# A change to a kernel

A Trainium2 kernel in Tile. Each change is traced through the code before it is run; then its result is given, and at the end why.

## The inputs

From the reference program:

~~~python
D_MODEL = 1024
BATCH = 1
SEQ = 1024
DEPTH = 1
CHUNK = 64
PLE_DIM = 256
N_MIXERS = 3
LN_EPS = 1e-5
DEEPNORM_ALPHA = (2 * DEPTH) ** 0.25
DEEPNORM_BETA = (8 * DEPTH) ** -0.25
A_HEADS = 4
A_DK = D_MODEL // 8
A_DV = D_MODEL // 4
A_CONV = 4
B_HEADS = 4
B_DK = D_MODEL // 8
B_DV = D_MODEL // 4
B_RANK = 16
B_TAU = 16.0
C_EXPAND = 128
C_HEADS = D_MODEL // C_EXPAND
C_DV = D_MODEL // C_HEADS
N_EXPERTS = 16
N_GROUPS = 4
EXPERTS_PER_GROUP = N_EXPERTS // N_GROUPS
TOP_K = 2
D_EXPERT = D_MODEL // 2
N_A = (DEPTH + N_MIXERS - 1) // N_MIXERS
N_B = (DEPTH + N_MIXERS - 2) // N_MIXERS
N_C = DEPTH // N_MIXERS
A_PROJ = 2 * A_HEADS * A_DK + 2 * A_HEADS * A_DV + 2 * A_HEADS
B_PROJ = 2 * B_HEADS * B_DK + 2 * B_HEADS * B_DV + B_RANK
C_PROJ = 2 * C_HEADS * C_EXPAND + 2 * C_HEADS * C_DV
kernel_name = 'hybrid_mlstm_gla_hgrn2_moe_trunk'
~~~

The reference program's inputs, by name, type and shape:

~~~text
x: float32 [1, 1024, 1024]
p: float32 [1, 1, 1024, 256]
ln1_g: float32 [1, 1024]
ln1_b: float32 [1, 1024]
ln2_g: float32 [1, 1024]
ln2_b: float32 [1, 1024]
mlstm_w_in: float32 [1, 1024, 3080]
mlstm_conv: float32 [1, 4, 1024]
mlstm_gate_b: float32 [1, 8]
mlstm_norm_g: float32 [1, 1024]
mlstm_w_out: float32 [1, 1024, 1024]
gla_w_in: float32 [0, 1024, 3088]
gla_w_a2: float32 [0, 16, 512]
gla_b_a: float32 [0, 512]
gla_norm_g: float32 [0, 1024]
gla_w_out: float32 [0, 1024, 1024]
hgrn_w_in: float32 [0, 1024, 4096]
hgrn_lb: float32 [1, 1024]
hgrn_norm_g: float32 [0, 1024]
hgrn_w_out: float32 [0, 1024, 1024]
router_w: float32 [1024, 16]
router_b: float32 [16]
exp_w_gate: float32 [1, 16, 1024, 512]
exp_w_up: float32 [1, 16, 1024, 512]
exp_w_down: float32 [1, 16, 512, 1024]
ple_w_proj: float32 [1, 256, 1024]
ple_w_gate: float32 [1, 1024, 1024]
~~~

## The kernel

This version passes the check below. Parts that the changes do not touch are left out, as marked.

~~~python
import math
from contextlib import ExitStack
from functools import partial
import numpy as np
import concourse.bacc as bacc
import concourse.bass as bass
import concourse.tile as tile
from concourse import mybir
from concourse.bass_utils import run_bass_kernel_spmd
F32 = mybir.dt.float32
F32R = mybir.dt.float32r
BF = mybir.dt.bfloat16
# ... lines 13 to 16 left out
PSUM = bass.MemoryType.PSUM
DRAM = bass.MemoryType.DRAM
T = 1024
D = 1024
NT = T // 128
ND = D // 128
H = 4
DK = 128
DV = 256
NE = 16
DE = 512
NF = DE // 128
PLE = 256
EPS = 1e-5
ALPHA = 2.0 ** 0.25
KSCALE = DK ** -0.5
BIG = 1.0e38
NMINI = 8
OVER = 128 * NE + 64 * NMINI
NOVER = 16
ORDER = [r for p in zip(range(NMINI), range(NMINI, NE)) for r in p] + list(range(NE - NMINI, NMINI))
POOL_SHARE = 4
POOL_PHASE = 0
# ... lines 40 to 48 stand in the diff
PR = 300
PR1 = 200
ZB = 4
IAT = 1
TH = 1
TV = 1
ADG = 1
ZG = (1, 2, 3, 4, 5, 6, 7)
HS, HV, HG = 1024, 1024, 1024
NB = dict(xg=2, xt=2, ht=2, yo=2, e=2)
def trunk(ctx, tc, io, out):
    nc = tc.nc
    V, S, G, PE, SP = nc.vector, nc.scalar, nc.gpsimd, nc.tensor, nc.sync
    def pool(name, bufs=1, **kw):
        return tc.tile_pool(name=name, bufs=bufs, **kw)
    def f32(ap):
        return ap.bitcast(F32)
    CONV = [None]
    MM = []
    def split(hi, lo, src, eng=None):
        n = src.shape[-1]
        part = lambda a, i, w: a[..., i:i + w] if w < n else a
        eng = eng or V
        wh = HS if n == 2048 else n
        wl = (HV if eng is V else HG) if n == 2048 else n
        for i in range(0, n, wh):
            CONV[0] = S.activation(part(hi, i, wh), part(src, i, wh), AF.Copy)
        for i in range(0, n, wl):
            ins = eng.tensor_tensor(part(lo, i, wl), part(src, i, wl), part(f32(hi), i, wl), op=ALU.subtract)
        return ins
    def product(ps, terms, start=True, stop=True):
        n = len(terms)
        for i, (a, b) in enumerate(terms):
            ins = PE.matmul(ps, a, b, start=start and i == 0, stop=stop and i == n - 1)
        MM.append(ins.ins)
    const = ctx.enter_context(pool("const"))
    dram = ctx.enter_context(tc.tile_pool(name="dram", bufs=1, space=DRAM))
# ... lines 86 to 88 left out
    x1_d = dram.tile([T, D], F32, name="x1_d")
# ... lines 90 to 92 left out
    identr = const.tile([128, 128], F32R, name="identr")
# ... lines 94 to 99 left out
    slot = rt.tile([128, 2, NT], I32, name="slot")
# ... lines 101 to 110 left out
    slots1 = rt.tile([128, 192], BF, name="slots1")
    tokid = rt.tile([128, NT, 2], BF, name="tokid")
    pcol = rt.tile([128, 1], F32, name="pcol")
    trb = rt.tile([128, 2, 128], BF, name="trb")
    rb = rt.tile([128, NE], F32, name="rb")
    LG = rt.tile([128, NT, NE], F32, name="LG")
# ... lines 117 to 120 left out
    AB = rt.tile([128, NE, NT], BF, name="AB")
    RS = rt.tile([128, NE, NT], BF, name="RS")
    def routing_constants(p):
        s192 = p.tile([128, 1056], F32, name="s192", tag="wr", bufs=3)[:, :192]
        tk0 = p.tile([128, 1056], F32, name="tk0", tag="wr", bufs=3)[:, :2 * NT].rearrange("p (c i) -> p c i", c=NT)
        S.dma_start(c16, io["c16"].to_broadcast([128, 3, NE]))
        S.dma_start(pcol, io["pcol"])
        S.dma_start(s192, io["s192"].to_broadcast([128, 192]))
        S.dma_start(tk0, io["tokid"])
        S.dma_start(rb, io["rb"].to_broadcast([128, NE]))
# ... lines 131 to 137 left out
    pw = ExitStack()
    with ExitStack() as pa:
        xpool = pa.enter_context(pool("xT"))
        wpool = pa.enter_context(pool("wA"))
        pmm = pa.enter_context(pool("pmm", bufs=3, space=PSUM))
        pr = ExitStack()
        rp = pr.enter_context(pool("rec", bufs=2, side="right"))
        psm = pr.enter_context(pool("psm", bufs=2, space=PSUM, side="right"))
        pnu = pr.enter_context(pool("pnu", bufs=2, space=PSUM, side="right"))
        puu = pr.enter_context(pool("puu", bufs=1, space=PSUM, side="right"))
# ... lines 148 to 150 left out
        XH = [xpool.tile([128, ND, 512], F32R, name=f"xh{i}") for i in range(2)]
        XL = [xpool.tile([128, ND, 512], F32R, name=f"xl{i}") for i in range(2)]
        def load_x(half, k2):
            raw = rp.tile([128, T], F32, name="xr", tag="qk", bufs=4)
# ... lines 155 to 157 left out
        def load_w(src, n):
            raw = wpool.tile([128, 1056], F32, name="wr", tag="wr", bufs=3)[:, :n]
            SP.dma_start(raw, src)
            hi = wpool.tile([128, 1056], F32R, name="wh", tag="wh", bufs=4)[:, :n]
            lo = wpool.tile([128, 1056], F32R, name="wl", tag="wl", bufs=4)[:, :n]
            split(hi, lo, raw)
            return hi, lo
        QK = {}
        def qk_units(*us, first=False):
# ... lines 167 to 171 left out
            for half in range(2):
                ps = {u: pmm.tile([128, 512], F32, name="mm") for u in us}
# ... lines 174 to 193 left out
        def vo_product(ps, w, t):
            half, o = divmod(t, 4)
            for k in range(ND):
                wh, wl = w[k // 4]
                xh = XH[half][:, k, 128 * o:128 * o + 128]
                xl = XL[half][:, k, 128 * o:128 * o + 128]
# ... lines 200 to 203 left out
        def v_unit(h):
            n = 264 if h == 0 else 256
            w = vo_weights(io["wv0"] if h == 0 else io["wv"][h - 1], n)
            for t in range(NT):
                ps = pmm.tile([128, 512], F32, name="mm")
# ... lines 209 to 219 left out
        def o_unit(h, w):
            for t in range(NT):
                ps = pmm.tile([128, 512], F32, name="mm")
                vo_product(ps[:, :256], w, t)
                sg = wpool.tile([128, 256], F32, name="sg", bufs=2)
# ... lines 225 to 230 left out
        def gates():
# ... lines 232 to 242 left out
            mm = rp.tile([H, 3, NT], F32, name="mrow", bufs=1)
            mx = rp.tile([H, NT + 1], F32, name="mst", bufs=1)
            V.memset(mx[:, 0:1], 0.0)
            pt = psm.tile([128, 128], F32, name="sm")
# ... lines 247 to 249 left out
            br = [pmm.tile([128, 512], F32, name="mm") for _ in range(2)]
# ... lines 251 to 262 left out
            wi = rp.tile([128, NT, 128], F32, name="wi", tag="wt", bufs=2)[:H]
# ... lines 264 to 286 left out
        def rec(h):
# ... lines 288 to 296 left out
            q, kk = QK[2 * h], QK[2 * h + 1]
            C = CH = CL = None
            small = lambda name: rp.tile([128, 128], F32R, name=name)
            for c in range(NT):
# ... lines 301 to 308 left out
                ph, pl = small("ph"), small("pl")
                split(ph, pl, P)
                vh, vl = VH[h, c], VL[h, c]
                nu = pnu.tile([128, 258], F32, name="nu")
                if c:
                    qs = rp.tile([128, 128], F32, name="qs")
                    G.tensor_tensor(qs, q[:, cs], wb[:, c], op=ALU.mult)
                    sh, sl = small("sh"), small("sl")
                    split(sh, sl, qs, G)
                    product(nu, [(sh, CH), (sh, CL), (sl, CH)], True, False)
                product(nu, [(ph, vh), (ph, vl), (pl, vh)], c == 0, True)
                nb = rp.tile([128, 256], F32, name="nb", bufs=3)
                S.activation(nb, nu[:, :256], AF.Copy)
                SP.dma_start(num_d[c, :, h], nb)
# ... lines 323 to 328 left out
                PE.transpose(kn, kk[:, cs], ident)
                uh, ul = small("uh"), small("ul")
                sc = wks[:, c, h:h + 1]
                S.activation(uh, kn, AF.Copy, scale=sc)
                V.scalar_tensor_tensor(ul, kn, sc, f32(uh), op0=ALU.mult, op1=ALU.subtract)
                U = puu.tile([128, 258], F32, name="U")
                product(U, [(uh, vh), (uh, vl), (ul, vh)])
# ... lines 336 to 343 left out
                split(CH, CL, C)
        S.dma_start(cm, io["cm"])
        S.dma_start(taps, io["taps"])
        S.dma_start(gbias, io["gbias"].to_broadcast([128, 2 * H]))
        S.dma_start(sel, io["sel"])
        V.tensor_copy(identr, ident)
# ... lines 350 to 352 left out
        V.memset(epsa, EPS / ALPHA ** 2)
# ... lines 354 to 358 left out
        for h in range(H):
            rec(h)
            if h == 1:
                zt = rp.tile([128, T], F32, name="zt", tag="mb", bufs=1)
                G.memset(zt, 0.0)
                for i in range(NOVER):
                    SP.dma_start(y_d[OVER + 128 * i:OVER + 128 * i + 128], zt)
# ... lines 366 to 373 left out
        pr.close()
        wo = pw.enter_context(pool("wout", side="right", reuse_waits="tile"))
        yp = pw.enter_context(pool("yp", side="right", reuse_waits="tile"))
        ptr = ctx.enter_context(pool("ptr2", bufs=3, space=PSUM, side="right", reuse_waits="tile"))
        pix = ctx.enter_context(pool("pix2", bufs=1, space=PSUM, side="right", reuse_waits="tile"))
        routing_constants(wpool)
        ng = wo.tile([128, ND], F32, name="ng")
        S.dma_start(ng, io["ng"])
        rr = wo.tile([128, ND, NE], F32, name="rr")
        lncol = wo.tile([128, 2, ND], F32, name="lncol")
        S.dma_start(rr, io["rw"])
        S.dma_start(lncol, io["lncol"])
# ... lines 386 to 388 left out
        V.tensor_tensor(rd, rd, flo, op=ALU.max)
        V.reciprocal(rd, rd)
        V.tensor_tensor(tmp, rd, rd, op=ALU.mult)
        V.tensor_tensor(tmp, tmp, ssq, op=ALU.mult)
        S.activation(tmp, tmp, AF.Sqrt, bias=epsc, scale=1.0 / DV)
        V.reciprocal(tmp, tmp)
        V.tensor_tensor(hs, rd, tmp, op=ALU.mult)
        WH, WL = [], []
        def load_wout(k):
            raw = wpool.tile([128, 1056], F32, name="wr", tag="wr", bufs=3)[:, :D]
            SP.dma_start(raw, io["wout"][:, k])
            wh = wo.tile([128, D], F32R, name=f"woh{k}")
            wl = wo.tile([128, D], F32R, name=f"wol{k}")
            S.activation(wh, raw, AF.Copy, scale=ng[:, k:k + 1])
            V.scalar_tensor_tensor(wl, raw, ng[:, k:k + 1], f32(wh), op0=ALU.mult, op1=ALU.subtract)
            WH.append(wh)
            WL.append(wl)
        o_unit(2, w2)
        for k in range(ND):
            if k == 2:
# ... lines 409 to 428 stand in the diff
            SP.dma_start(nm, num_d[t])
            SP.dma_start(sg, sig_d[t])
            for h in range(H):
                V.scalar_tensor_tensor(nm[:, h], nm[:, h], hs[:, h, t:t + 1], sg[:, h],
                                       op0=ALU.mult, op1=ALU.mult)
            yh = yp.tile([128, D], F32R, name="yh")
            yl = yp.tile([128, D], F32R, name="yl")
# ... lines 436 to 442 stand in the diff
        return rawp.tile([128, 2048], F32, name="wraw")
    pmm = ctx.enter_context(pool("pmm2", bufs=4, space=PSUM, reuse_waits="tile"))
    HOME = {}
    def mt(shape, dt, name, tag=None, **kw):
        return HOME[tag or name].tile(shape, dt, name=name, tag=tag or name, **{"bufs": 2, **kw})
    def home(p, names):
        HOME.update({n: p for n in names.split()})
    pieces = [0]
    PIECES = {}
    def new_piece(kind):
        p = PIECES[kind]
        p.append(p.pop(0))
        lo = p[-1].tile([128, 2048], F32R, name="wlo")
        return p[-1].tile([128, 2048], F32R, name="whi"), lo
    def split_piece(raw, shape, into, eng=None):
        hi, lo = new_piece(into) if isinstance(into, int) else into
        pieces[0] += 1
        split(hi, lo, raw, eng or (G if pieces[0] % 4 == 0 else V))
        a, b = shape
        return (hi.rearrange("p (a b) -> p a b", a=a), lo.rearrange("p (a b) -> p a b", a=a))
    QUEUE, clock = [], [0]
    def queue_piece(raw, shape, kind):
        hi, lo = new_piece(kind)
        pieces[0] += 1
        eng = G if pieces[0] % 4 == 0 else V
        left = [2]
        def chunk(c):
            S.activation(hi[:, c], raw[:, c], AF.Copy)
            eng.tensor_tensor(lo[:, c], raw[:, c], f32(hi)[:, c], op=ALU.subtract)
            left[0] -= 1
        for i in range(2):
            QUEUE.append(partial(chunk, slice(1024 * i, 1024 * i + 1024)))
        a, b = shape
        return (hi.rearrange("p (a b) -> p a b", a=a), lo.rearrange("p (a b) -> p a b", a=a), left)
# ... lines 477 to 484 left out
    def load_part(fetch, m, eng=None):
        res = []
        for half in range(2):
            shape = (4, 512) if m < 2 else (2, D)
            if fetch is None:
                res.append(split_piece(RAW[m, half], shape, m, eng and eng[half]))
            else:
                raw = new_raw()
                fetch(raw, m, half)
                res.append(queue_piece(raw, shape, m))
        return res
    def find_tokens(e, parts, nt=NT, p=None, pi=None):
        pi = pi or pix.tile([128, 512], F32, name="pi")
        new = p.tile if p else mt
        idx = [new([128, 1], I32, name="idx", bufs=3) for _ in parts]
        idf = new([128, 2, 2], F32, name="idf", bufs=1)
        for j, (a, b) in enumerate(parts):
            for c in range(nt):
                PE.matmul(pi[:b - a, 2 * j:2 * j + 2], e[:, c, a:b], tokid[:, c], start=c == 0, stop=c == nt - 1)
        for j, (a, b) in enumerate(parts):
            V.tensor_copy(idf[:b - a, j], pi[:b - a, 2 * j:2 * j + 2])
            V.tensor_tensor(idx[j][:b - a], idf[:b - a, j, 0:1], idf[:b - a, j, 1:2], op=ALU.add)
        return idx
    def gather_x(idx, n, rows=T):
        xg = mt([128, D], F32, name="xg")
        GATH[0] = G.indirect_dma_start(out=xg[:n], out_offset=None, in_=x1_d[:rows],
                                       in_offset=bass.IndirectOffsetOnAxis(ap=idx[:n, :1], axis=0))
        return xg, n
    def cut(xg, n):
        xh = mt([128, D], F32R, name="xh", bufs=1)
        xl = mt([128, D], F32R, name="xl", bufs=1)
        LAST[0] = split(xh[:n], xl[:n], xg[:n])
        return xh, xl
    def tr_full(res, hi, lo, nk, name):
        both = nk == NF and mt([128, 2, nk, 128], F32R, name=name)
        for i, src in enumerate((hi, lo)):
            dst = both[:, i] if both else mt([128, nk, 128], F32R, name=f"{name}{i}")
            res.append(dst)
            for q in range(nk // 4):
                pt = ptr.tile([128, 4, 128], F32R, name="tr")
                for k in range(4):
                    kk = 4 * q + k
                    PE.transpose(pt[:, k], src[:, 128 * kk:128 * kk + 128], identr)
                with tc.high_priority(offset=200):
                    if i == 0:
                        CONV[0] = S.activation(dst[:, 4 * q:4 * q + 4], f32(pt), AF.Copy)
                    else:
                        LAST[0] = V.tensor_copy(dst[:, 4 * q:4 * q + 4], f32(pt))
                yield
    def tr_mini(res, hi, lo, nk, name):
        dst = mt([128, nk, 128], F32R, name=name, bufs=1)
        res.append(dst)
        for q in range(nk // 4):
            pt = ptr.tile([128, 4, 128], F32R, name="tr")
            for k in range(4):
                kk = 4 * q + k
                for i, src in enumerate((hi, lo)):
# ... lines 542 to 547 left out
    def first_full(res, x, w):
        ps = pmm.tile([128, 512], F32, name="mm")
        res.append(ps)
        xh, xl = x
# ... lines 552 to 556 left out
    def first_mini(res, x, w, name):
        ps = pmm.tile([128, 512], F32, name="mm")
        for k in range(ND):
            wh, wl = use(w[k // 4])
            product(ps, [(x[0][:, k], wh[:, k % 4]), (x[0][:, k], wl[:, k % 4])], k == 0, k == ND - 1)
            if k == ND - 1:
                dst = mt([64, DE], F32, name=name, bufs=1)
# ... lines 564 to 566 left out
    def part(f, *a):
        res = []
        return res, f(res, *a)
    def run(chain, n=NT * NE, also=None, first=0, every=1):
        for i, _ in zip(range(n), chain):
            tick()
            if also and i >= first and (i - first) % every == 0:
                next(also, None)
        if also:
            for _ in also:
                pass
    def now(chain):
        for _ in chain:
            pass
# ... lines 581 to 584 left out
    def silu(g, n):
        sg = mt([128, DE], F32, name="sg", bufs=1)
# ... lines 587 to 591 left out
    def halves(sg, n):
        hb = mt([128, 2, DE], F32R, name="hh", bufs=1)
        hh, hl = hb[:, 0], hb[:, 1]
        split(hh[:n], hl[:n], sg[:n])
        return hh, hl
    def full_out(h, w, dst):
        hh, hl = h
        yo = mt([128, D], F32, name="yo")
        for n in range(2):
            ps = pmm.tile([128, 512], F32, name="mm")
            ns = slice(512 * n, 512 * n + 512)
            for k in range(NF):
                wh, wl = use(w[k // 2])
                product(ps, [(hh[:, k], wh[:, k % 2, ns]), (hh[:, k], wl[:, k % 2, ns]),
                             (hl[:, k], wh[:, k % 2, ns])], k == 0, k == NF - 1)
                if k == NF - 1:
                    S.activation(yo[:, ns], ps, AF.Copy)
                    if n:
                        dst(yo)
                yield
    def mini_out(h, w, dst):
        yo = mt([128, D], F32, name="yo")
        for n in range(2):
            ps = pmm.tile([128, 512], F32, name="mm")
            ns = slice(512 * n, 512 * n + 512)
            for k in range(NF):
                wh, wl = use(w[k // 2])
                product(ps, [(h[0][:, k], wh[:, k % 2, ns]), (h[0][:, k], wl[:, k % 2, ns])],
                        k == 0, k == NF - 1)
                if k == NF - 1:
                    fold(ps, yo[:64, ns])
                    if n:
                        dst(yo)
                yield
    LAST, GATH = [None], [None]
    FETCH, IDX, X, XM, WG, WU, WD, EM = ({} for _ in range(8))
    mini = lambda i: ORDER[i] < NMINI
    def fetcher(r):
        if r == 0:
            FETCH[0] = lambda raw, m, half: SP.dma_start(raw, W3[m][0, half])
            return
        ev = SP.value_load(rid[0:1, ORDER[r]:ORDER[r] + 1], min_val=0, max_val=NE - 1)
        def fetch(raw, m, half):
            SP.dma_start(raw, W3[m][bass.ds(ev, 1), half].rearrange("o p f -> (o p) f"))
        FETCH[r] = fetch
    def mark(r):
        width = 192 if mini(r) else 128
        v = val[:, ORDER[r]]
        e = mt([128, NT, 192], BF, name="e")
# ... lines 641 to 643 left out
    def locate(r):
        idx = find_tokens(EM[r], [(0, 128), (128, 192)] if mini(r) else [(0, 128)])
        X[r] = gather_x(idx[0], 128)
        if mini(r):
            XM[r] = gather_x(idx[1], 64)
    def cut_rows(r):
        X[r] = cut(*X[r])
    def cut_mini(r):
        XM[r] = cut(*XM[r])
    def turn(r):
        parts, X[r] = X[r], []
        return tr_full(X[r], *parts, ND, "xt")
    def turn_mini(r):
        parts, XM[r] = XM[r], []
        return tr_mini(XM[r], *parts, ND, "xm")
    def extra_piece(src, kind):
        raw = new_raw()
        SP.dma_start(raw, src)
        return queue_piece(raw, (2, D), kind)
    def embed(ts):
        for t in ts:
            if t % 2 == 0:
                pbuf = new_raw().rearrange("p (a d) -> p a d", a=2)
            PP.append(pbuf[:, t % 2])
            for n in range(2):
                ns = slice(512 * n, 512 * n + 512)
                ps = pmm.tile([128, 512], F32, name="mm")
                for k in range(2):
                    ts = slice(128 * t, 128 * t + 128)
                    product(ps, [(pxt[0][:, k, ts], pwt[0][:, k, ns]), (pxt[0][:, k, ts], pwt[1][:, k, ns]),
                                 (pxt[1][:, k, ts], pwt[0][:, k, ns])], k == 0, k == 1)
                S.activation(PP[t][:, ns], ps, AF.Copy)
    PP = []
    pm_, pe_ = ExitStack(), ExitStack()
    with ExitStack() as pb_:
        sp = pb_.enter_context(pool("outs", reuse_waits="tile"))
        op = pb_.enter_context(pool("outp", bufs=2, reuse_waits="tile"))
        RW = sp.tile([128, ND, 2, NE], F32R, name="RW", bufs=1)
        RZ = sp.tile([128, ND, 2, NE], F32R, name="RZ", bufs=1)
        st2 = sp.tile([32, NE], F32, name="st2", bufs=1)
        S.dma_start(st2, io["st2"])
        gr = sp.tile([128, 2, ND, NE], F32, name="gr", bufs=1)
        ones = sp.tile([128, 128], F32, name="ones", bufs=1)
        cs = sp.tile([128, 2, NE], F32, name="cs", bufs=1)
        V.memset(ones, 1.0)
        for i in range(2):
            V.tensor_tensor(gr[:, i], rr, lncol[:, i, :, None].to_broadcast([128, ND, NE]), op=ALU.mult)
        split(RW[:, :, 0], RW[:, :, 1], gr[:, 0])
        V.tensor_copy(RZ[:, :, 0], f32(RW[:, :, 0]))
        V.memset(f32(RZ[:, :, 1]), 0.0)
        V.tensor_reduce(cs, gr.rearrange("p a k e -> p a e k"), axis=AX.X, op=ALU.add)
        pc = pix.tile([128, 512], F32, name="pi")
# ... lines 696 to 716 stand in the diff
            V.reciprocal(mv[:, 2:3], mv[:, 2:3])
            V.scalar_tensor_tensor(mv[:, 3:4], mv[:, 0:1], -1.0, mv[:, 2:3], op0=ALU.mult, op1=ALU.mult)
# ... lines 719 to 728 stand in the diff
            else:
# ... lines 730 to 747 stand in the diff
            tmp_ = lambda *sh: sp.tile([128, *sh], F32, name=f"sel{len(tmps)}_{n}", bufs=1 if n > 1 else 2)
            tmps = []
            def new(*sh):
                t = tmp_(*sh)
                tmps.append(t)
                return t
            over = lambda a, k: a[:, :, None].to_broadcast([128, n, k])
            flat = lambda a: a.rearrange("p c g -> p (c g)")
            lg, sc = LG[:, c0:c1], SC[:, c0:c1]
            bm, sm, sl = new(n), new(n), new(n, NE)
            V.tensor_reduce(bm, lg, axis=AX.X, op=ALU.max)
            tt(sc, lg, over(bm, NE), op=ALU.subtract)
            S.activation(sc, sc, AF.Exp)
            V.tensor_reduce(sm, sc, axis=AX.X, op=ALU.add)
            V.reciprocal(sm, sm)
# ... lines 763 to 779 left out
            def first_max(o, a, k, inv=False):
                V.tensor_reduce(bm, a, axis=AX.X, op=ALU.max)
# ... lines 782 to 786 left out
                    tt(o, o, r, op=ALU.mult)
                V.tensor_reduce(bm, o, axis=AX.X, op=ALU.max)
                if n == 1:
                    V.tensor_scalar(o, o, bm, -BIG if inv else None, op0=ALU.is_lt if inv else ALU.is_equal,
                                    **(dict(op1=ALU.mult) if inv else {}))
                else:
                    tt(o, o, over(bm, k), op=ALU.is_lt if inv else ALU.is_equal)
                    if inv:
                        V.tensor_scalar(o, o, -BIG, None, op0=ALU.mult)
            first_max(t2, t1, 4, True)
            tt(s4, s4, flat(t2)[:, :, None].to_broadcast([128, n * 4, 4]), op=ALU.add)
            first_max(OH[:, 0, c0:c1], sl, NE)
            V.scalar_tensor_tensor(sl, OH[:, 0, c0:c1], -3.0 * BIG, sl, op0=ALU.mult, op1=ALU.add)
            first_max(OH[:, 1, c0:c1], sl, NE)
# ... lines 801 to 808 stand in the diff
            PE.matmul(p[:, :EARLY], trb[:, 1], inc, start=False, stop=True)
            PE.matmul(p[:, 8:9], trb[:, 1], inc[:, EARLY - 1:EARLY], start=True, stop=True)
            v = val0[:, :EARLY]
            V.scalar_tensor_tensor(v, p[:, :EARLY], 128.0, ab, op0=ALU.is_lt, op1=ALU.mult)
            V.scalar_tensor_tensor(v, p[:, :EARLY], 1.0, v, op0=ALU.add, op1=ALU.mult)
# ... lines 814 to 870 stand in the diff
        home(pm_.enter_context(pool("moem", reuse_waits="tile")), "xm hm gs us fold e")
        last = NE - 1
        first_slot = lambda i: 128 * ORDER[i] + 64 * min(ORDER[i], NMINI)
        space = [mt([128, D], F32, name="space", tag=f"xt{i}") for i in range(2)]
        used = [0, 0]
        def carve(*shape):
            n = math.prod(shape)
            j = 0 if used[0] + n <= D else 1
            v = space[j][:, used[j]:used[j] + n]
            used[j] += n
            assert used[j] <= D
            if len(shape) > 1:
                names = "abc"[:len(shape)]
                v = v.rearrange(f"p ({' '.join(names)}) -> p {' '.join(names)}", **dict(zip(names, shape)))
# ... lines 885 to 891 left out
        def fetch(r, m):
            return load_part(FETCH[r], m)
        def out_full(r, h):
            b0 = first_slot(r)
            return full_out(h, WD[r], lambda yo: SP.dma_start(y_d[b0:b0 + 128], yo))
        def out_mini(r, h):
            b0 = first_slot(r) + 128
            return mini_out(h, WD[r], lambda yo: SP.dma_start(y_d[b0:b0 + 64], yo[:64]))
        WU[0] = load_part(None, 1, eng=[dict(V=V, G=G)[c] for c in EU])
        g, chain = part(first_full, X[0], WG[0])
        now(chain)
        WD[0] = fetch(0, 2)
        incl = mt([128, 2 * D], BF, name="incl", tag="xg")[:, :NE * NT].rearrange("p (e c) -> p e c", e=NE)
        V.tensor_tensor_scan(flat(incl), flat(RS), flat(AB), 0.0, op0=ALU.mult, op1=ALU.add)
        pp = pmm.tile([128, 512], F32, name="mm")
        cntp, prefp = pp[:, NT * NE:NT * NE + NE], pp[:, :NT * NE]
        PE.matmul(prefp, trb[:, 0], flat(AB), start=True, stop=False)
        PE.matmul(prefp, trb[:, 1], flat(incl), start=False, stop=True)
        PE.matmul(cntp, trb[:, 1], incl[:, :, NT - 1], start=True, stop=True)
        prefs = carve(NE, NT)
        pref = prefs.rearrange("p e c -> p c e")
        cnt, key, rank, cap, base, ob, idr, exc, osl, dlt, zero16 = (r1() for _ in range(11))
# ... lines 914 to 916 left out
        V.tensor_scalar(prefs[:, 0, EARLY:], prefs[:, 0, EARLY:], skip, None, op0=ALU.subtract)
        V.scalar_tensor_tensor(val0, prefs[:, 0], 192.0, AB[:, 0], op0=ALU.is_lt, op1=ALU.mult)
        V.scalar_tensor_tensor(val0, prefs[:, 0], 1.0, val0, op0=ALU.add, op1=ALU.mult)
        with tc.high_priority(offset=PRE):
            eb = mt([128, NT, 64], BF, name="eb", tag="ht")
            for c in range(NT):
                V.tensor_scalar(eb[:, c], slots1[:, 128:192], val0[:, c:c + 1], None, op0=ALU.is_equal)
            XM[0] = gather_x(find_tokens(eb, [(0, 64)])[0], 64)
        V.scalar_tensor_tensor(key, cntp, 16.0, keyb, op0=ALU.mult, op1=ALU.add)
# ... lines 926 to 928 left out
        V.tensor_reduce(rank, big, axis=AX.X, op=ALU.add)
        V.tensor_scalar(cap, rank, float(NMINI), 64.0, op0=ALU.is_lt, op1=ALU.mult)
        tt(big2, cols(rank), rows(io16), op=ALU.is_equal)
        V.tensor_scalar(cap, cap, 128.0, None, op0=ALU.add)
# ... lines 933 to 935 left out
        V.tensor_reduce(idr, big2, axis=AX.X, op=ALU.add)
        V.scalar_tensor_tensor(v1, pref, 1.0, fit, op0=ALU.add, op1=ALU.mult)
# ... lines 938 to 944 left out
        V.tensor_reduce(rk, qk, axis=AX.X, op=ALU.add)
        V.tensor_reduce(va, pk, axis=AX.X, op=ALU.add)
# ... lines 947 to 953 left out
        V.tensor_scalar(base, rank, float(NMINI), 64.0, op0=ALU.min, op1=ALU.mult)
        V.scalar_tensor_tensor(base, rank, 128.0, base, op0=ALU.mult, op1=ALU.add)
# ... lines 956 to 961 left out
        V.tensor_reduce(ob, ob8, axis=AX.X, op=ALU.add)
        V.memset(zero16, 0.0)
        V.tensor_tensor_scan(oend, ob, zero16, 0.0, op0=ALU.add, op1=ALU.add)
        tt(obase, oend, ob, op=ALU.subtract)
        V.tensor_copy(trips, oend[:, NE - 1:NE])
        V.scalar_tensor_tensor(osl, obase, 128.0, cap, op0=ALU.mult, op1=ALU.subtract)
        V.tensor_scalar(osl, osl, float(OVER), None, op0=ALU.add)
# ... lines 969 to 972 left out
        tt(smat, smat, fit, op=ALU.add)
        for k in range(2):
            tt(qk[:, k], OH[:, k], smat, op=ALU.mult)
        V.tensor_reduce(slf, qk, axis=AX.X, op=ALU.add)
        V.tensor_copy(slot, slf)
        for k in range(2):
            tt(qk[:, k], OH[:, k], SC, op=ALU.mult)
        V.tensor_reduce(wtk, qk, axis=AX.X, op=ALU.add)
        wsum = carve(NT)
        tt(wsum, wtk[:, 0], wtk[:, 1], op=ALU.add)
        V.tensor_scalar(wsum, wsum, ALPHA, None, op0=ALU.mult)
        V.reciprocal(wsum, wsum)
        tt(wtk, wtk, wsum[:, None, :].to_broadcast([128, 2, NT]), op=ALU.mult)
        V.memset(cur, 0.0)
# ... lines 987 to 993 stand in the diff
        u, chain = part(first_full, X[0], WU[0])
        run(chain)
        hf = halves(gated(sg, u[0], 128), 128)
        cut_mini(0)
        chain = turn_mini(0)
        now(chain)
        gm, chain = part(first_mini, XM[0], WG[0], "gs")
        run(chain, 4)
        fetcher(1)
        fetcher(2)
        ht, tchain = part(tr_full, *hf, NF, "ht")
        now(tchain)
        run(chain)
        WG[1] = fetch(1, 0)
        chain = out_full(0, ht)
        run(chain, 2)
        locate(1)
        mark(2)
        run(chain)
        sg = silu(gm[0], 64)
        um, chain = part(first_mini, XM[0], WU[0], "us")
        run(chain, 4)
        cut_rows(1)
        run(chain)
        WU[1] = fetch(1, 1)
        sg = gated(sg, um[0], 64)
        now(turn(1))
        hm = halves(sg, 64)
# ... lines 1022 to 1024 left out
        g, chain = part(first_full, X[1], WG[1])
        run(chain, 5)
        hmt, c2 = part(tr_mini, *hm, NF, "hm")
        now(c2)
        run(chain)
        sg = silu(g[0], 128)
        WG[2] = fetch(2, 0)
        run(out_mini(0, hmt))
        WD[1] = fetch(1, 2)
        for r in range(1, NE):
            if r + 2 < NE:
                fetcher(r + 2)
            u, chain = part(first_full, X[r], WU[r])
            run(chain, 2)
# ... lines 1039 to 1042 left out
            if r == 1:
                run(chain, also=turn(2), first=2)
                cut_mini(2)
            elif r < last and mini(r + 1):
                run(chain, also=turn_mini(r + 1), first=2, every=2)
            else:
                run(chain)
            hf = halves(gated(sg, u[0], 128), 128)
            if mini(r):
                sg = silu(gm[0], 64)
                um, chain = part(first_mini, XM[r], WU[r], "us")
                run(chain)
                sg = gated(sg, um[0], 64)
            if r < last:
                WU[r + 1] = fetch(r + 1, 1)
            else:
                WU[NE] = [extra_piece(io["pgw"][i], 1) for i in range(2)]
            ht, tchain = part(tr_full, *hf, NF, "ht")
            if r < last:
                g, chain = part(first_full, X[r + 1], WG[r + 1])
                if mini(r):
                    run(chain, 4)
                    now(tchain)
                    hm = halves(sg, 64)
                    if r + 2 < NE:
                        cut_rows(r + 2)
                    run(chain)
                elif r == 1:
                    run(chain, also=turn_mini(2), first=4, every=2)
                else:
                    run(chain)
                if r + 2 < NE and not mini(r + 1):
                    WG[r + 2] = fetch(r + 2, 0)
            now(tchain)
            if r < last:
                sg = silu(g[0], 128)
            if r < last and mini(r + 1):
                gm, chain = part(first_mini, XM[r + 1], WG[r + 1], "gs")
                run(chain, 4)
                if r + 2 < NE:
                    cut_rows(r + 2)
                run(chain)
                if r + 2 < NE:
                    WG[r + 2] = fetch(r + 2, 0)
            if r + 1 == last:
                pwt = extra_piece(io["ppw"], 0)
                pxt = extra_piece(io["pt"], 0)
            if r == last:
                raws = [new_raw() for _ in range(2)]
# ... lines 1092 to 1113 left out
        with tc.If(n_over > 0), tc.For_i(0, n_over):
            ohb = mt([128, 2, NE], F32, name="ohb", tag="ohb", bufs=1)
# ... lines 1116 to 1119 left out
            ef = mt([128, 4], F32, name="ef", bufs=1)
            V.tensor_reduce(ef[:, 0:1], ohb[:, 0], axis=AX.X, op=ALU.add)
            wi = mt([128, 4], I32, name="wi", bufs=1)
# ... lines 1123 to 1128 left out
            def fetch(m):
                for half in range(2):
                    G.indirect_dma_start(out=own[half][1], out_offset=None,
                                         in_=W3[m].rearrange("e i p f -> (e i p) f"),
                                         in_offset=bass.IndirectOffsetOnAxis(ap=wi[:, half:half + 1], axis=0))
# ... lines 1134 to 1140 left out
            svb = mt([128, 2, NT], BF, name="svb", bufs=1)
# ... lines 1142 to 1147 left out
            idx = find_tokens(e2[:, 0], [(0, 128)])[0]
# ... lines 1149 to 1157 left out
            ht, chain = part(tr_full, *hf, NF, "ht")
            now(chain)
            hh, hl = ht
            for k in range(NF):
                wh, wl = W[k // 2]
                for n in range(2):
                    ns = slice(512 * n, 512 * n + 512)
                    product(gu[n], [(hh[:, k], wh[:, k % 2, ns]), (hh[:, k], wl[:, k % 2, ns]),
                                    (hl[:, k], wh[:, k % 2, ns])], k == 0, k == NF - 1)
            yo = mt([128, D], F32, name="yo")
# ... lines 1168 to 1174 left out
        op = pe_.enter_context(pool("fin", bufs=2, reuse_waits="tile"))
        AD = G if ADG else V
        def sums2(t):
            ts = slice(128 * t, 128 * t + 128)
            y = [op.tile([128, D], F32, name=f"y{k}") for k in range(2)]
            for k in range(2):
                G.indirect_dma_start(out=y[k], out_offset=None, in_=y_d,
                                     in_offset=bass.IndirectOffsetOnAxis(ap=slot[:, k, t:t + 1], axis=0))
# ... lines 1183 to 1189 left out
            bs = mt([128, 2, 6], F32, name="bs")
            for n in range(2):
                V.bn_stats(bs[:, n], z[:, 512 * n:512 * n + 512])
            mv = mt([128, 4], F32, name="mv", bufs=3)
# ... lines 1194 to 1198 left out
        def norm2(t, z, mv):
            V.scalar_tensor_tensor(z, z, mv[:, 0:1], g2, op0=ALU.subtract, op1=ALU.mult)
            xh = mt([128, D], F32R, name="xh", bufs=1)
            xl = mt([128, D], F32R, name="xl", bufs=1)
# ... lines 1203 to 1207 left out
        def turn2(xh, xl):
            res = []
            for i, src in enumerate((xh, xl)):
                dst = mt([128, ND, 128], F32R, name=f"x2t{i}", tag=f"xt{i}")
                for q in range(2):
                    pt = ptr.tile([128, 4, 128], F32R, name="tr")
                    for k in range(4):
                        kk = 4 * q + k
# ... lines 1216 to 1227 left out
        with tc.high_priority(offset=PR):
# ... lines 1229 to 1232 left out
        with tc.high_priority(offset=PR):
            x2t = turn2(*x2)
        with tc.high_priority(offset=PR1):
            Z[1] = sums2(1)
            x2 = norm2(1, *Z[1])
        for t in range(NT):
# ... lines 1239 to 1246 left out
            for n in range(2):
                ns = slice(512 * n, 512 * n + 512)
                ps = pmm.tile([128, 512], F32, name="mm")
# ... lines 1250 to 1309 left out
def _build(nc, shapes):
    io = {n: nc.dram_tensor(n, s, F32, kind="ExternalInput").ap() for n, s in shapes.items()}
# ... lines 1312 to 1320 left out
~~~

## The check

Each version is built for the chip and then run in the instruction-level simulator with its race detector on. The run must end, and the outputs must be finite and agree with the reference within bounds. A version can fail by a data race, a semaphore race, a deadlock, NaN or inf, wrong values, a read of memory that it has not written, or a refusal by the build. The simulator fills memory that was never written with NaN and refuses most reads of bytes that still belong to an earlier tile. Tile gives a tile its slot at its first write; tiles of one tag take their slots in the order in which the code first writes them, while other ready work may be reordered; a deadlock over slots is found when the kernel is built.

## Change 1, to the kernel above

~~~diff
--- before.py
+++ after.py
@@ -40,9 +40,10 @@
 EARLY = 6
 RATE = 2
 THM = 5
-MAN = lambda E: {E.PE, E.Activation, E.DVE, E.Pool}
+MAN = lambda E: {E.Activation, E.DVE, E.Pool}
 PRE = 300
-PK = 4
+YS = 1
+PRZ = 200
 EG = 'GG'
 EU = 'VG'
 NPP = 0
@@ -409,20 +410,21 @@
                 w3 = o_weights(3)
             load_wout(k)
         def transposed(p, hi, lo, tagbase):
-            res = []
-            for i, src in enumerate((hi, lo)):
-                dst = p.tile([128, ND, 128], F32R, name=f"{tagbase}{i}")
+            res = [p.tile([128, ND, 128], F32R, name=f"{tagbase}{i}") for i in range(2)]
+            def steps():
                 for half in range(2):
-                    pt = ptr.tile([128, 4, 128], F32R, name="tr")
-                    for k in range(4):
-                        kk = 4 * half + k
-                        PE.transpose(pt[:, k], src[:, 128 * kk:128 * kk + 128], identr)
-                    if i == 0:
-                        S.activation(dst[:, 4 * half:4 * half + 4], f32(pt), AF.Copy)
-                    else:
-                        V.tensor_copy(dst[:, 4 * half:4 * half + 4], f32(pt))
-                res.append(dst)
-            return res
+                    for i, src in enumerate((hi, lo)):
+                        pt = ptr.tile([128, 4, 128], F32R, name="tr")
+                        for k in range(4):
+                            kk = 4 * half + k
+                            PE.transpose(pt[:, k], src[:, 128 * kk:128 * kk + 128], identr)
+                        dst = res[i][:, 4 * half:4 * half + 4]
+                        if i == 0:
+                            S.activation(dst, f32(pt), AF.Copy)
+                        else:
+                            V.tensor_copy(dst, f32(pt))
+                        yield
+            return res, steps()
         def mixed(t, p):
             nm = yp.tile([128, H, DV], F32, name="nm")
             sg = yp.tile([128, H, DV], F32, name="sgm")
@@ -436,7 +438,9 @@
             split(yh, yl, nm.rearrange("p h e -> p (h e)"), G)
             return transposed(p, yh, yl, "yt")
         o_unit(3, w3)
-        yt = mixed(0, yp)
+        yt, chain = mixed(0, yp)
+        for _ in chain:
+            pass
     W3 = (io["eg"], io["eu"], io["ed"])
     rawp = ctx.enter_context(pool("wraw", bufs=4, reuse_waits="tile"))
     def new_raw():
@@ -696,21 +700,27 @@
         PE.matmul(pc[:, :2 * NE], ones, cs.rearrange("p a e -> p (a e)"), start=True, stop=True)
         V.tensor_copy(cs.rearrange("p a e -> p (a e)"), pc[:, :2 * NE])
         MV = {}
-        def project(t, yt, ps, n):
+        def project(t, yt):
             yth, ytl = yt
-            ns = slice(512 * n, 512 * n + 512)
-            for k in range(ND):
-                product(ps, [(yth[:, k], WH[k][:, ns]), (yth[:, k], WL[k][:, ns]),
-                             (ytl[:, k], WH[k][:, ns])], k == 0, k == ND - 1)
-        def norm1(t, z, xr):
+            z = op.tile([128, D], F32, name="zres")
+            xr = op.tile([128, D], F32, name="xres")
+            SP.dma_start(xr, io["x"][128 * t:128 * t + 128])
             bs = sp.tile([128, 2, 6], F32, name="bs", bufs=2)
             xh = op.tile([128, D], F32R, name="xh2")
             xl = op.tile([128, D], F32R, name="xl2")
+            ZX[t] = z, (xh, xl)
             for n in range(2):
                 ns = slice(512 * n, 512 * n + 512)
-                V.scalar_tensor_tensor(z[:, ns], xr[:, ns], ALPHA, PSZ[t, n], op0=ALU.mult, op1=ALU.add)
-                split(xh[:, ns], xl[:, ns], z[:, ns], V if t == NT - 1 else G)
-                V.bn_stats(bs[:, n], z[:, ns])
+                ps = pmm.tile([128, 512], F32, name="mm")
+                for k in range(ND):
+                    product(ps, [(yth[:, k], WH[k][:, ns]), (yth[:, k], WL[k][:, ns]),
+                                 (ytl[:, k], WH[k][:, ns])], k == 0, k == ND - 1)
+                    if k == ND - 1:
+                        with tc.high_priority(offset=PRZ):
+                            V.scalar_tensor_tensor(z[:, ns], xr[:, ns], ALPHA, ps, op0=ALU.mult, op1=ALU.add)
+                            split(xh[:, ns], xl[:, ns], z[:, ns], V if n or t == NT - 1 else G)
+                            V.bn_stats(bs[:, n], z[:, ns])
+                    yield
             mv = sp.tile([128, 4], F32, name="mv", bufs=3)
             V.bn_aggr(mv[:, 0:2], bs)
             S.activation(mv[:, 2:3], mv[:, 1:2], AF.Sqrt, bias=epsc)
@@ -719,10 +729,9 @@
             shift = sp.tile([128, NE], F32, name="shift", bufs=3)
             V.scalar_tensor_tensor(shift, cs[:, 0], mv[:, 3:4], cs[:, 1], op0=ALU.mult, op1=ALU.add)
             MV[t] = mv, shift
-            return xh, xl
         def store1(t, z):
             mv = MV[t][0]
-            if t == NT - 1 and "GG" != "SV":
+            if t == NT - 1:
                 S.activation(z, z, AF.Identity, bias=mv[:, 3:4], scale=mv[:, 2:3])
                 G.tensor_tensor(z, z, g1, op=ALU.mult)
                 G.tensor_tensor(z, z, b1, op=ALU.add)
@@ -730,18 +739,23 @@
                 V.scalar_tensor_tensor(z, z, mv[:, 0:1], g1, op0=ALU.subtract, op1=ALU.mult)
                 V.scalar_tensor_tensor(z, z, mv[:, 2:3], b1, op0=ALU.mult, op1=ALU.add)
             return SP.dma_start(x1_d[128 * t:128 * t + 128], z)
-        def logits(t, x):
-            xth, xtl = transposed(op, *x, "xt")
+        def logits(t):
+            xt, turn = transposed(op, *ZX[t][1], "xt")
+            yield from turn
             pl = pix.tile([128, 512], F32, name="pi")
             for k in range(ND):
-                product(pl[:32, :128], [(RW[:, k].rearrange("p a e -> p (a e)"), xth[:, k]),
-                                        (RZ[:, k].rearrange("p a e -> p (a e)"), xtl[:, k])],
+                product(pl[:32, :128], [(RW[:, k].rearrange("p a e -> p (a e)"), xt[0][:, k]),
+                                        (RZ[:, k].rearrange("p a e -> p (a e)"), xt[1][:, k])],
                         k == 0, k == ND - 1)
-            lt = sp.tile([32, 128], F32, name="lt", bufs=2)
-            V.tensor_copy(lt, pl[:32, :128])
+            with tc.high_priority(offset=PRZ):
+                lt = sp.tile([32, 128], F32, name="lt", bufs=2)
+                V.tensor_copy(lt, pl[:32, :128])
+            yield
             PE.matmul(pl[:, 256:256 + NE], lt, st2, start=True, stop=True)
             mv, shift = MV[t]
-            V.scalar_tensor_tensor(LG[:, t], pl[:, 256:256 + NE], mv[:, 2:3], shift, op0=ALU.mult, op1=ALU.add)
+            with tc.high_priority(offset=PRZ):
+                V.scalar_tensor_tensor(LG[:, t], pl[:, 256:256 + NE], mv[:, 2:3], shift, op0=ALU.mult, op1=ALU.add)
+            yield
         def select(c0, c1):
             n = c1 - c0
             tt = V.tensor_tensor
@@ -801,8 +815,8 @@
             tt(AB[:, :, c0:c1].rearrange("p e c -> p c e"), OH[:, 0, c0:c1], OH[:, 1, c0:c1], op=ALU.add)
         def first_tokens():
             ab = AB[:, 0, :EARLY]
-            inc = yp.tile([128, EARLY], BF, name="inc", tag="sgm")
-            e = yp.tile([128, EARLY, 128], BF, name="e0", tag="nm")
+            inc = sp.tile([128, EARLY], BF, name="inc")
+            e = yp.tile([128, EARLY, 128], BF, name="e0", tag="sgm")
             p = pmm.tile([128, 512], F32, name="mm")
             V.tensor_tensor_scan(inc, RS[:, 0, :EARLY], ab, 0.0, op0=ALU.mult, op1=ALU.add)
             PE.matmul(p[:, :EARLY], trb[:, 0], ab, start=True, stop=False)
@@ -814,57 +828,73 @@
             for c in range(EARLY):
                 V.tensor_scalar(e[:, c], slots1[:, :128], v[:, c:c + 1], None, op0=ALU.is_equal)
             V.tensor_scalar(skip, p[:, 8:9], 128.0, 128.0, op0=ALU.min, op1=ALU.subtract)
-            return find_tokens(e, [(0, 128)], EARLY, sp, p[:, 16:32])[0]
-        PSZ, RAW = {}, {}
+            yield
+            idx = find_tokens(e, [(0, 128)], EARLY, sp, p[:, 16:32])[0]
+            xg = op.tile([128, D], F32, name="xg0", tag="xres")
+            GATH[0] = G.indirect_dma_start(out=xg, out_offset=None, in_=x1_d[:128 * EARLY],
+                                           in_offset=bass.IndirectOffsetOnAxis(ap=idx, axis=0))
+            xh = op.tile([128, D], F32R, name="xh0", tag="xh2")
+            xl = op.tile([128, D], F32R, name="xl0", tag="xl2")
+            split(xh, xl, xg)
+            X[0] = xh, xl
+            yield
+        ZX, RAW = {}, {}
+        manual = ExitStack()
+        manual.enter_context(tc.manual_schedule(engines={mybir.EngineType.PE}))
+        lchain = fchain = None
         for t in range(NT):
+            chain = project(t, yt)
+            run(chain, 2)
+            if t == EARLY + 1:
+                run(chain, 1)
+                fchain = first_tokens()
+                with tc.high_priority(offset=PRE):
+                    next(fchain)
             if t:
-                logits(t - 1, xs)
-                if t == EARLY - 1:
+                lchain = logits(t - 1)
+                run(lchain, 2)
+                run(chain, 2)
+                run(lchain, 2)
+                run(chain, 3)
+                run(lchain, 1)
+                if fchain:
                     with tc.high_priority(offset=PRE):
+                        next(fchain)
+                run(chain, 2)
+                run(lchain, 1)
+                with tc.high_priority(offset=PRE):
+                    if t == EARLY - 1:
                         select(0, t)
-                elif t >= EARLY:
-                    with tc.high_priority(offset=PRE):
+                    elif t >= EARLY:
                         select(t - 1, t)
-                        if t == EARLY:
-                            idx0 = first_tokens()
-            for n in range(2):
-                ps = pmm.tile([128, 512], F32, name="mm")
-                PSZ[t, n] = ps
-                project(t, yt, ps, n)
-                if n == 0 and t + 1 < NT:
-                    ytn = mixed(t + 1, op)
-            yt = ytn
-            if t == NT - 1:
-                pw.close()
-                home(pe_.enter_context(pool("moe", side="right", reuse_waits="tile")),
-                     "xh xl xt0 xt1 ht sg hh yo idx idf ohb ef wi svb bs mv")
-                wp = [pe_.enter_context(pool(f"moew{i}", side="right", reuse_waits="tile")) for i in range(2)]
-                PIECES[0] = wp
-                home(pe_.enter_context(pool("moex", side="right", reuse_waits="tile")), "xg")
-                fetcher(0)
-                with tc.high_priority(offset=PRE):
-                    X[0] = cut(*gather_x(idx0, 128, 128 * EARLY))
-                    WG[0] = load_part(None, 0, eng=[dict(V=V, G=G)[c] for c in EG])
-                    now(turn(0))
-            xr = op.tile([128, D], F32, name="xres")
-            SP.dma_start(xr, io["x"][128 * t:128 * t + 128])
-            if t == 4:
-                with tc.issue_after(stored.ins):
-                    for m in range(2):
-                        for half in range(2):
-                            RAW[m, half] = new_raw()
-                            SP.dma_start(RAW[m, half], W3[m][0, half])
-            z = op.tile([128, D], F32, name="zres")
-            xs = norm1(t, z, xr)
+                store1(t - 1, ZX[t - 1][0])
             if t == 0:
                 g1 = op.tile([128, D], F32, name="g1", bufs=1)
                 b1 = op.tile([128, D], F32, name="b1", bufs=1)
                 S.dma_start(g1, io["ln1_g"].to_broadcast([128, D]))
                 S.dma_start(b1, io["ln1_b"].to_broadcast([128, D]))
-            if t == NT - 1:
-                logits(t, xs)
-                select(t, NT)
-            stored = store1(t, z)
+            if t + 1 < NT:
+                yt, ychain = mixed(t + 1, op)
+                run(chain, NT * NE, ychain, YS)
+            if t == 4:
+                for m in range(2):
+                    for half in range(2):
+                        RAW[m, half] = new_raw()
+                        SP.dma_start(RAW[m, half], W3[m][0, half])
+            run(chain)
+        pw.close()
+        home(pe_.enter_context(pool("moe", side="right", reuse_waits="tile")),
+             "xh xl xt0 xt1 ht sg hh yo idx idf ohb ef wi svb bs mv")
+        wp = [pe_.enter_context(pool(f"moew{i}", side="right", reuse_waits="tile")) for i in range(2)]
+        PIECES[0] = wp
+        home(pe_.enter_context(pool("moex", side="right", reuse_waits="tile")), "xg")
+        fetcher(0)
+        lchain = logits(NT - 1)
+        now(turn(0))
+        WG[0] = load_part(None, 0, eng=[dict(V=V, G=G)[c] for c in EG])
+        now(lchain)
+        select(NT - 1, NT)
+        store1(NT - 1, ZX[NT - 1][0])
     with pe_:
         wp = [pe_.enter_context(pool(f"moew{i}", reuse_waits="tile")) for i in range(2, 6)]
         PIECES[1], PIECES[2] = wp[:2], wp[2:]
@@ -987,7 +1017,6 @@
         V.memset(cur[:, 0:1], float(OVER - 1))
         mark(1)
         n_over = nc.values_load(trips[0:1, 0:1], min_val=0, max_val=NOVER)
-        manual = ExitStack()
         E = mybir.EngineType
         manual.enter_context(tc.manual_schedule(engines=MAN(E)))
         sg = silu(g[0], 128)
~~~

### Trace

1. Hunks in order.
- Constants: `MAN` drops `E.PE`; `PK` goes; `YS = 1` and `PRZ = 200` are new.
- `transposed` returns two tiles and a generator of 4 steps. It uses PSUM tag `tr` (3 slots) and destinations `yt0/yt1`, `xt0/xt1`.
- `mixed(0, yp)` is drained at once.
- `project` absorbs `norm1`: tags `zres`, `xres`, `xh2`, `xl2`, `mm`, with 16 yields.
- `store1` loses a constant condition.
- `logits` becomes a generator on `pi`, with 4+1+1 yields.
- `first_tokens`: `inc` moves to `sp`, `e0` to tag `sgm`; it takes over gather and split through tags `xres`, `xh2`, `xl2`.
- The main loop is re-interleaved under a PE manual schedule; pool closing and the last tile move after it.
- The later `manual = ExitStack()` goes.

2. Generator accounting. `run` uses `zip(range(n), chain)`, with `range` first, so no step is lost at the limit. For t=1..6 the chain takes 2, 2, 3, 2 = 9 steps, then `run(chain, NT * NE, ychain, YS)` takes the other 7 and the tail holding `bn_aggr` and `MV[t]`. `lchain` takes 2+2+1+1 = 6, which is all its yields, and nothing follows its last one. `ychain` starts at i=1 and gets 4 steps; any remainder is drained. For t=0: 2 steps, then 14. For t=7: 2+1+2+3+2 = 10, then `run(chain)` takes 6 and the tail. `MV[t-1]` and `ZX[t-1]` therefore exist before `logits(t - 1)` reads them.

3. Is `yt` replaced while project(t) is suspended? `project(t, yt)` binds its argument when called, so `yt, ychain = mixed(t + 1, op)` does not alter it. yt0(t+1) takes the slot of yt0(t-1), whose readers on PE ended in trip t-1. Every step of ychain is emitted by the end of trip t, so project(t+1) reads written tiles.

4. Slots with PE in program order: can PE wait for a release standing later on PE? `mm` has 4 slots. The order near the end is ps(6,0), ps(6,1), ps(7,0), p of `first_tokens`, ps(7,1). p takes ps(5,1)'s slot and ps(7,1) takes ps(6,0)'s; both are released by the `V.scalar_tensor_tensor(z...)` of earlier trips. That instruction needs zres(t), in the slot of zres(t-2), which `store1(t - 2, ...)` stored during trip t-1. It also needs xres(t), in xres(t-2)'s slot. Neither hangs on a later PE instruction. The three `tr` slots are released by copies to xt or yt, whose old readers are earlier PE work.

5. `pi` has one slot. pl(t-1) ends with the LG read on V; pl(t) is first written a trip later. The second matmul, `pl[:, 256:256 + NE]` with start=True, clears bits of the bank, but the first group is finished and `lt` was copied out, which this matmul reads. As the Trainium skill's PSUM page states, such a start clears bits, not data. Bank sharing with V is ordered through the tile's dependencies.

6. t=7, `xh2` sharing: could xh0 be first written before xh2(7), so that both want the wrong slot? By the second `next(fchain)` the chain has taken 2+1+2+3 = 8 steps, i.e. k=0..7 of n=0. The eighth issues `split(xh[:, ns], ...)` ahead of its yield. Code order is xh2(7), then xh0. xh0 takes xh2(6)'s slot, read by the four transpose steps of logits(6), which came earlier (lchain 2+2+1). logits(7) still reads xh2(7) in the other slot, so two slots suffice. xg0 follows xres(7) and takes xres(6)'s slot.

7. Data for the early gather. At t=5 select(0,5) runs, at t=6 select(5,6), so AB columns 0..5 are written before `first_tokens` at t=7. store1(0..5) were emitted at t=1..6, so x1_d rows 0..767 are written and ordered by the DRAM tile. `inc` is written by the scan before its reads. `e0`, 6*128*2 = 1536 bytes, fits `sgm`'s 4096, and mixed(7) in trip 6 was that tag's last user. `e` covers all six columns before `find_tokens`. `p[:, 16:32]` supplies the two columns used, distinct from 0..5 and 8. `idx` is the full [128,1] tile that the gather indexes.

8. Priority contexts: each `with tc.high_priority(offset=PRZ)` in the generators closes before a `yield`, so none is suspended open. Those opened around `next(fchain)` likewise wrap complete calls.

9. Pool closing. `pw.close()` follows the full project(7), the last reader of WH and WL, and follows the reads of e0. `moe`, `moew0/1` and `moex` open on the right as previously; logits(7) uses only `op`, `sp`, `ptr`, `pix` and `const`, still open. PE order is turn(0), then logits(7). turn(0) waits for xh0, which needs gather, stores and slots from steps 6 and 7; none depends on logits(7), so no cycle. X[0] is a tuple that `turn` unpacks, and `tr_full` refills the list with `xt0`, `xt1` from HOME, set just above. `incl` is now first user of tag `xg`, and `cut_mini(0)` of `xh`; each writes what it reads.

10. RAW: the `issue_after` edge goes. It was an order hint; four `wraw` slots hold the four loads, and `split_piece` reads after each DMA by tile dependency. `stored` has no printed reader left.

11. PE between loop and MoE is now in code order too. `pp` matmuls, the eb `find_tokens` and `values_load` each wait for V work built only from earlier PE results. Old wait partners are all tracked by Tile. Space grows only by `inc`, 12 bytes before padding.

12. Second `manual.enter_context(... MAN(E))` nests inside the PE one; with PE out of `MAN` the sets are disjoint. How nesting combines is not printed, nor is `manual.close()`; the surviving name `manual` serves both. `tick` on an empty QUEUE is in left-out lines, and so cannot be judged.

13. Weighing: no printed line yields a fault. The riskiest new access is xh0 in `xh2`, closed by `run(chain, 1)` at t=7, which puts the first write of xh2(7) ahead of it. The residual risk is a build refusal or slot deadlock under the nested manual schedule. The forecast is a pass.

Verdict before the run: it passes the check (chance of passing: 77 in 100).

### Result

The version passed the check.

## Why change 1 passed

A near version deadlocked:

~~~text
DeadlockException: Deadlock detected!
Tile wraw_6191 (needed by I-6192, InstDMACopy from kernel.py::635) is waiting for a slot of tag 'wraw' (without tag= or offset=, a tile's tag is its name) of pool 'wraw' (bufs=4); all of that tag's slots are held by wraw_5399, wraw_5401, wraw_5403, wraw_5405.
Tile pi_5880 (needed by I-5881, InstMatmult from kernel.py::83) is waiting for a slot of tag 'pi' (without tag= or offset=, a tile's tag is its name) of pool 'pix2' (bufs=1); all of that tag's slots are held by pi_5821.
If the tiles on a line above must be live at the same time, raise bufs= for their tag or give some of them another tag.
[cut]
~~~

From that version to this one:

~~~diff
--- before.py
+++ after.py
@@ -818,5 +818,5 @@
             inc = sp.tile([128, EARLY], BF, name="inc")
             e = yp.tile([128, EARLY, 128], BF, name="e0", tag="sgm")
-            p = pix.tile([128, 512], F32, name="pi")
+            p = pmm.tile([128, 512], F32, name="mm")
             V.tensor_tensor_scan(inc, RS[:, 0, :EARLY], ab, 0.0, op0=ALU.mult, op1=ALU.add)
             PE.matmul(p[:, :EARLY], trb[:, 0], ab, start=True, stop=False)
~~~

The weakest place is trip t = 7, where `first_tokens` is cut in two around the first five of the six steps of `logits(6)` while PE is under `tc.manual_schedule(engines={mybir.EngineType.PE})`. The first `next(fchain)` writes `p`. The second runs `find_tokens(e, [(0, 128)], EARLY, sp, p[:, 16:32])`, whose matmuls write `p` again. Between them `run(lchain, 1)` emits the `pl` matmuls.

In the near version `p` came from `pix`, tag `pi`, one slot. `pl` then needed the slot `p` held, while `p` could be released only after matmuls standing behind `pl` on PE. The message shows this wait: `pi_5880`, for an `InstMatmult`, behind `pi_5821`. The message does not name them, but its line `kernel.py::83` is the `PE.matmul` of `product`, by which, in the printed lines, only `pl` among the `pi` tiles is written; as the two versions differ only in the pool of `p`, the holder is `p` and the waiter is `pl` of logits(6). The `wraw` line is likely a consequence.

`p = pmm.tile([128, 512], F32, name="mm")` moves `p` to four slots and leaves `pi` to `pl`. No other `mm` tile is first written while `p` is unfinished: by the second `next(fchain)` project(7) has taken 2+1+2+3 = 8 steps, all on ps(7,0); ps(7,1) starts at the ninth.

The deciding rule, from code and message: a slot must not need a release behind its waiter on an engine kept in order. The kernel before also used `pmm`, and there `first_tokens` ran whole after `logits`.

The trace in hindsight. The forecast was right. Step 4 decided it: it asked whether PE can wait for a release standing later on PE and placed `p` in `mm`, recounted as ps(5,1)'s slot, with ps(7,1) taking ps(6,0)'s. Step 6's eight steps also recount. What step 4 left unsaid is that `p` itself stays unreleased while `pl` of `logits(6)` is first written, and step 5 did not name `pl` as the tile that would collide were `p` in `pi`. The slot rule of step 3 holds only from t = 2 on, since the `yt` tiles of t = 0 are in `yp` and not in `op`. The result settles the doubt of step 12 about the nested manual schedules, which rested on left-out lines, as far as build and simulator go. No run on the chip is shown.

To carry over. When a generator holding a PSUM tile is split around other matmuls on an engine kept in code order, list every tile of its tag first written between the halves and check that the tag's slots cover them with the held tile.
